# A change to a kernel

A Trainium2 kernel in raw Bass for eight cores. Each change is traced through the code before it is run; then its result is given, and at the end why.

## The inputs

From the reference program:

~~~python
D_MODEL = 1024
BATCH = 8
SEQ = 2048
DEPTH = 1
D_MIX = 2 * D_MODEL
D_A = D_MIX // 2
D_B = D_MIX - D_A
A_GROUPS = 8
A_GROUP_DIM = D_A // A_GROUPS
A_CHUNK = 128
B_HEADS = 4
B_DK = D_B // 2 // B_HEADS
B_DV = D_B // B_HEADS
B_GATE_RANK = 16
B_GATE_TAU = 16.0
B_CHUNK = 64
D_IN = 3 * D_A + 2 * B_HEADS * B_DK + 2 * D_B + B_GATE_RANK
EPS = 1e-6
def setup_inputs(seed: int = 0) -> dict:
    key = jax.random.key(seed)
    ks = jax.random.split(key, 13)
    f32 = jnp.float32
    nrm = lambda k, shp, sc: jax.random.normal(k, shp, f32) * sc
    return {
        "x": jax.random.normal(ks[0], (BATCH, SEQ, D_MODEL), f32),
        "pre_norm_g": 1.0 + nrm(ks[1], (DEPTH, D_MODEL), 0.02),
        "w_in": nrm(ks[2], (DEPTH, D_MODEL, D_IN), D_MODEL ** -0.5),
        "w_a2": nrm(ks[3], (DEPTH, B_GATE_RANK, B_HEADS * B_DK), B_GATE_RANK ** -0.5),
        "b_a2": nrm(ks[4], (DEPTH, B_HEADS * B_DK), 0.1),
        "a_ln_g": 1.0 + nrm(ks[5], (DEPTH, D_A), 0.02),
        "a_ln_b": nrm(ks[6], (DEPTH, D_A), 0.02),
        "a_w_s": nrm(ks[7], (DEPTH, A_GROUPS, A_CHUNK, A_CHUNK), A_CHUNK ** -0.5),
        "a_b_s": 1.0 + nrm(ks[8], (DEPTH, A_GROUPS, A_CHUNK), 0.02),
        "b_norm_g": 1.0 + nrm(ks[9], (DEPTH, D_B), 0.02),
        "w_out": nrm(ks[10], (DEPTH, D_MIX, D_MODEL), D_MIX ** -0.5),
        "post_norm_g": 1.0 + nrm(ks[11], (DEPTH, D_MODEL), 0.02),
    }
~~~

## The kernel

This version passes the check below.

~~~python
import math
import numpy as np
import concourse.bass as bass
import concourse.mybir as mybir
from concourse.bass_utils import run_bass_kernel_spmd
F32 = mybir.dt.float32
BF16 = mybir.dt.bfloat16
AF = mybir.ActivationFunctionType
ALU = mybir.AluOpType
D = 1024
SEQ = 2048
NT = SEQ // 128
D_IN = 6160
EPS = 1e-6
C_AU, C_AV, C_AG, C_Q, C_K, C_V, C_BG, C_LR = 0, 1024, 2048, 3072, 3584, 4096, 5120, 6144
WBLOCKS = [("lr", C_LR, 16), ("v0", C_V, 512), ("q", C_Q, 512), ("k", C_K, 512), ("v1", C_V + 512, 512),
           ("bg0", C_BG, 512), ("bg1", C_BG + 512, 512), ("av0", C_AV, 512), ("av1", C_AV + 512, 512),
           ("au0", C_AU, 512), ("au1", C_AU + 512, 512), ("ag0", C_AG, 512), ("ag1", C_AG + 512, 512)]
G = 4
K_ID, K_TRIL, K_END = 0, 128, 256
def host_consts():
    c = np.zeros((128, K_END), np.float32)
    c[:, K_ID:K_ID + 128] = np.eye(128, dtype=np.float32)
    j = np.arange(128)[:, None]
    i = np.arange(128)[None, :]
    c[:, K_TRIL:K_TRIL + 128] = (j <= i).astype(np.float32)
    return c
def relayout_w_in(w):
    w3 = w.reshape(8, 128, D_IN).transpose(1, 0, 2)
    parts = [w3[:, :, c0:c0 + n].reshape(128, 8 * n) for (k, c0, n) in WBLOCKS]
    return np.ascontiguousarray(np.concatenate(parts, axis=1))
def relayout_w_out(w):
    return np.ascontiguousarray(w.reshape(16, 128, 2, 512).transpose(1, 2, 0, 3)).reshape(128, 16 * D)
NB = 6
def list_of_uses(ntiles):
    uses = []
    uses += [("hT", 0), ("lr", 0), ("hT", 1), ("gl", 0), ("lr", 1), ("hT", 2), ("v0", 0), ("gl", 1), ("lr", 2), ("v0", 1), ("hT", 3),
             ("gl", 2), ("lr", 3), ("v0", 2), ("gl", 3), ("v0", 3)]
    uses += [("q", 0), ("q", 1), ("q", 2), ("q", 3), ("k", 0), ("k", 1), ("kdT", 0), ("sc", 0), ("k", 2), ("v1", 0), ("kdT", 1), ("sc", 1),
             ("k", 3), ("v1", 1), ("kdT", 2), ("sc", 2), ("v1", 2), ("kdT", 3), ("sc", 3), ("v1", 3)]
    for t in range(G):
        uses += [("bg0", t), ("bg1", t)]
        uses += [("Q", t - 1)] if t in (1, 2) else []
        uses += [("boT", t - 1)] if t else []
        uses += [("kv0", t), ("kv1", t)]
    uses += [("av0", 0), ("av1", 0), ("boT", G - 1), ("au0", 0), ("au1", 0)]
    for t in range(1, G):
        uses += [("av0", t), ("av1", t), ("sp0", t - 1), ("sp1", t - 1), ("ag0", t - 1), ("ag1", t - 1), ("au0", t), ("au1", t)]
    uses += [("sp0", G - 1), ("sp1", G - 1), ("hT", G), ("ag0", G - 1), ("ag1", G - 1), ("lr", G), ("gl", G)]
    for t in range(G, ntiles):
        more = t + 1 < ntiles
        uses += [("v0", t), ("v1", t), ("av0", t), ("av1", t)]
        uses += [("boT", t - 1)] if t > G else []
        uses += [("hT", t + 1)] if more else []
        uses += [("q", t), ("k", t), ("au0", t), ("au1", t)]
        uses += [("lr", t + 1)] if more else []
        uses += [("kdT", t), ("sc", t), ("sp0", t), ("sp1", t), ("bg0", t), ("bg1", t), ("kv0", t), ("kv1", t), ("ag0", t), ("ag1", t)]
        uses += [("gl", t + 1)] if more else []
    return uses + [("boT", ntiles - 1)]
def build_nc(ntiles=NT):
    nc = bass.Bass("TRN2", target_bir_lowering=False, dynamic_dma_scratch_size=4096)
    seq = ntiles * 128
    x = nc.dram_tensor("x", [seq, D], F32, kind="ExternalInput").ap()
    pre_g = nc.dram_tensor("pre_g", [128, 8], F32, kind="ExternalInput").ap()
    w_in = nc.dram_tensor("w_in", [128, 8 * D_IN], F32, kind="ExternalInput").ap()
    w_a2 = nc.dram_tensor("w_a2", [16, 512], F32, kind="ExternalInput").ap()
    b_a2 = nc.dram_tensor("b_a2", [1, 512], F32, kind="ExternalInput").ap()
    ln_g = nc.dram_tensor("ln_g", [128, 8], F32, kind="ExternalInput").ap()
    ln_b = nc.dram_tensor("ln_b", [1, D], F32, kind="ExternalInput").ap()
    w_s = nc.dram_tensor("w_s", [128, 1024], F32, kind="ExternalInput").ap()
    b_s = nc.dram_tensor("b_s", [1, 1024], F32, kind="ExternalInput").ap()
    bn_g = nc.dram_tensor("bn_g", [128, 8], F32, kind="ExternalInput").ap()
    w_out = nc.dram_tensor("w_out", [128, 16 * D], F32, kind="ExternalInput").ap()
    post_g = nc.dram_tensor("post_g", [1, D], F32, kind="ExternalInput").ap()
    consts = nc.dram_tensor("consts", [128, K_END], F32, kind="ExternalInput").ap()
    out = nc.dram_tensor("out", [seq, D], F32, kind="ExternalOutput").ap()
    LNS = math.log(128.0 ** -0.5)
    TAU = 1.0 / 16
    sb = nc.alloc_sbuf_tensor
    flat = lambda a: a[:, :, :].rearrange("p h t -> p (h t)")
    heads = lambda a: a.rearrange("p (h t) -> p h t", h=4)
    wi = {k: sb("wi_" + k, [128, 8, n], BF16) for (k, c0, n) in WBLOCKS}
    wreg = sb("wreg", [128, 8192], F32)
    wo = wreg[:, :].bitcast(BF16).rearrange("p (a c n) -> p a c n", a=2, c=16)
    cst = sb("cst", [128, K_END], F32)
    identb = sb("identb", [128, 128], BF16)
    wTb = sb("wTb", [128, 8, 128], BF16)
    Qsb = sb("Qsb", [128, 8, 128], F32)
    pgB = sb("pgB", [128, D], F32)
    gt = sb("gt", [128, 8], F32)
    bng = sb("bng", [128, 8], F32)
    lng = sb("lng", [128, 8], F32)
    wa2x = sb("wa2x", [32, 512], BF16)
    mhalf = sb("mhalf", [128, 4], F32)
    lns_t = sb("lns_t", [128, 1], F32)
    keep = sb("keep", [128, 4, 128], F32)
    xn = sb("xn", [128, D], F32)
    NX = 2
    xr = [sb(f"xr{i}", [128, D], F32) for i in range(NX)]
    hb = sb("hb", [128, D], BF16)
    hTs = [sb(f"hT{i}", [128, 8, 128], BF16) for i in range(G)]
    usg = sb("usg", [128, 2048], F32)
    uT = usg[:, 0:1024].rearrange("p (g t) -> p g t", g=8)
    sgT = usg[:, 1024:2048].rearrange("p (g t) -> p g t", g=8)
    vg = sb("vg", [128, D], F32)
    bo = sb("bo", [128, D], BF16)
    sgB = sb("sgB", [128, D], F32)
    vb = sb("vb", [128, D], BF16)
    lrx = sb("lrx", [32, 128], BF16)
    cs = sb("cs", [128, 512], F32)
    edk = sb("edk", [128, 3072], F32)
    EX = sb("EX", [128, G + 1, 4, 2], F32)
    qeT = sb("qeT", [128, 512], BF16)
    qfT = sb("qfT", [128, 256], BF16)
    keT = sb("keT", [128, 4, 128], BF16)
    kdT = sb("kdT", [128, 4, 128], BF16)
    kd = sb("kd", [128, 512], BF16)
    scT = sb("scT", [128, 512], BF16)
    St = sb("St", [128, 4, 256], F32)
    Sb = sb("Sb", [128, 4, 256], BF16)
    boT = sb("boT", [128, 8, 128], BF16)
    aoT = sb("aoT", [128, 8, 128], BF16)
    t2 = sb("t2", [128, D], F32)
    stx = sb("stx", [128, 4, 3], F32)
    stat = sb("stat", [128, 40], F32)
    bnst = sb("bnst", [128, 12], F32)
    pb = [nc.alloc_psum_tensor(f"pb{i}", [128, 512], F32) for i in range(NB)]
    po = nc.alloc_psum_tensor("po", [128, 1024], F32)
    words = lambda home, a, n: home[:, a:a + n]
    half = lambda home, a, n: home[:, a:a + n // 2].bitcast(BF16)
    X_HOME = (2048, 3072, 7168, 6144)
    xn_ = [words(wreg, X_HOME[t], 1024) if t < G else xn[:, :] for t in range(ntiles)]
    cs_ = [heads(words(wreg, 512 * t, 512) if t < G else cs[:, :]) for t in range(ntiles)]
    vb_ = [half(wreg, 2048 + 512 * t, 1024) if t < G else vb[:, :] for t in range(ntiles)]
    qeT_ = [heads(half(wreg, 4096 + 256 * t, 512) if t < G else qeT[:, :]) for t in range(ntiles)]
    scT_ = [heads(half(wreg, 5120 + 256 * t, 512) if t < G else scT[:, :]) for t in range(ntiles)]
    kd_ = [half(wreg, 6144 + 256 * t, 512) if t < G else kd[:, :] for t in range(ntiles)]
    qfT_ = [heads(half(wreg, 7168 + 128 * t, 256) if t < G else qfT[:, :]) for t in range(ntiles)]
    odd = lambda t: t < G and t % 2 == 1
    Eq_ = [heads(t2[:, 0:768] if odd(t) else edk[:, 0:768]) for t in range(ntiles)]
    Ek_ = [heads(sgB[:, :] if odd(t) else edk[:, 768:1792]) for t in range(ntiles)]
    dc_ = [heads(usg[:, 0:1280] if odd(t) else edk[:, 1792:3072]) for t in range(ntiles)]
    groups = lambda a: a.rearrange("p (g t) -> p g t", g=8)
    boT_ = [groups(half(edk, 512 * t, 1024)) if t < G - 1 else boT[:, :, :] for t in range(ntiles)]
    aoT_ = [groups(half(edk, 1536 + 512 * t, 1024)) if t < G - 1 else aoT[:, :, :] for t in range(ntiles)]
    EX_ = [EX[:, min(t, G)] for t in range(ntiles)]
    squares = (sgB[:, :], vb[:, :], flat(boT), flat(aoT))
    sq_ = [squares[t] if t < G else hb[:, :] for t in range(ntiles)]
    hb_ = [bo if t in (1, 3) else hb for t in range(ntiles)]
    vn = bo
    t1 = t2[:, :].rearrange("p (g t) -> p g t", g=8)
    wTf = uT
    lnbB = sgT
    te, ve, se, ge, sy = nc.tensor, nc.vector, nc.scalar, nc.gpsimd, nc.sync
    sem = nc.alloc_semaphore
    full = [sem(f"full_{i}") for i in range(NB)]
    ld_cst, ld_wT, ld_lnb, ld_bs = sem("ld_cst"), sem("ld_wT"), sem("ld_lnb"), sem("ld_bs")
    ld_gt, ld_bng, ld_lng, ld_pgB = sem("ld_gt"), sem("ld_bng"), sem("ld_lng"), sem("ld_pgB")
    ld_wa2, ld_ba2 = sem("ld_wa2"), sem("ld_ba2")
    ld_x = [sem(f"ld_x{i}") for i in range(G)]
    ld_xn = sem("ld_xn")
    ld_xr = [sem(f"ld_xr{i}") for i in range(NX)]
    st_out = [sem(f"st_out{i}") for i in range(NX)]
    ld_w = {k: sem("ld_w_" + k) for (k, c0, n) in WBLOCKS}
    ld_wo = [sem(f"ld_wo{i}") for i in range(2)]
    s_zero, s_cast, s_wTf, s_Q = sem("zeroed"), sem("casts"), sem("wT_masked"), sem("Q_halves")
    s_ssx, s_msx, s_rx, s_hb, s_hT = sem("ssx"), sem("msx"), sem("rx"), sem("hb"), sem("hT")
    s_lrx, s_eg, s_sp, s_cs, s_dc = sem("lrx"), sem("exp_gate"), sem("softplus"), sem("decay_sum"), sem("decay_diff")
    s_Eq, s_Ek, s_EX = sem("Eq"), sem("Ek"), sem("EX")
    s_v = [sem(f"v_half{i}") for i in range(2)]
    s_qe, s_ke, s_kdT, s_kd, s_sc = sem("qeT_qfT"), sem("keT"), sem("kdT"), sem("kd"), sem("scT")
    s_Sb, s_St = sem("Sb"), sem("St_heads")
    s_vg, s_bns, s_mv, s_lve = sem("v_gelu_halves"), sem("bn_stats"), sem("bn_mv"), sem("ln_var_eps")
    s_lr, s_nmr, s_vn = sem("ln_rstd"), sem("ln_shift"), sem("vn")
    s_u, s_sgB, s_sgT = sem("u_halves"), sem("sgB_halves"), sem("sgT_halves")
    s_t1, s_u1, s_ao = sem("t1_halves"), sem("u_t1"), sem("aoT")
    s_o, s_sso, s_mso, s_ro, s_bo, s_boT = sem("o_psum"), sem("sso"), sem("mso"), sem("ro"), sem("bo"), sem("boT")
    s_y, s_ssy, s_msy, s_ry, s_yn, s_out = sem("y_psum"), sem("ssy"), sem("msy"), sem("ry"), sem("yn"), sem("out_tile")
    uses = list_of_uses(ntiles)
    number = {u: n for n, u in enumerate(uses)}
    claimed = [0]
    def read_by(what, t):
        return {"Q": (s_Q, t + 1), "hT": (s_hT, t + 1), "lr": (s_lrx, t + 1), "gl": (s_eg, t + 1),
                "v0": (s_v[0], t + 1), "v1": (s_v[1], t + 1), "boT": (s_boT, t + 1),
                "av0": (s_vg, 2 * t + 1), "av1": (s_vg, 2 * t + 2), "q": (s_qe, t + 1), "k": (s_kdT, t + 1),
                "au0": (s_u, 2 * t + 1), "au1": (s_u, 2 * t + 2), "kdT": (s_kd, t + 1), "sc": (s_sc, t + 1),
                "sp0": (s_t1, 2 * t + 1), "sp1": (s_t1, 2 * t + 2), "bg0": (s_sgB, 2 * t + 1), "bg1": (s_sgB, 2 * t + 2),
                "kv0": (s_St, 4 * t + 2), "kv1": (s_St, 4 * t + 4), "ag0": (s_sgT, 2 * t + 1), "ag1": (s_sgT, 2 * t + 2)}[what]
    def claim(what, t):
        n = number[what, t]
        assert n == claimed[0], (what, t)
        claimed[0] += 1
        if n >= NB:
            signal, count = read_by(*uses[n - NB])
            te.wait_ge(signal, count)
        return pb[n % NB]
    def done(what, t):
        return full[number[what, t] % NB]
    def filled(engine, what, t):
        n = number[what, t]
        engine.wait_ge(full[n % NB], n // NB + 1)
        return pb[n % NB]
    def wait_x(engine, t):
        if t < G:
            engine.wait_ge(ld_x[t], 16)
        else:
            engine.wait_ge(ld_xn, 16 * (t - G + 1))
    def sp_program():
        def load_xn(t):
            if t > G:
                sy.wait_ge(s_hb, t)
            sy.dma_start(out=xn_[t], in_=x[t * 128:(t + 1) * 128, :]).then_inc(ld_x[t] if t < G else ld_xn, 16)
        def load_xr(t):
            if t >= NX:
                sy.wait_ge(st_out[t % NX], 16 * (t // NX))
            sy.dma_start(out=xr[t % NX][:, :], in_=x[t * 128:(t + 1) * 128, :]).then_inc(ld_xr[t % NX], 16)
        def store(t):
            sy.wait_ge(s_out, t + 1)
            sy.dma_start(out=out[t * 128:(t + 1) * 128, :], in_=xr[t % NX][:, :]).then_inc(st_out[t % NX], 16)
        load_xn(0)
        sy.dma_start(out=cst[:, :], in_=consts[:, :]).then_inc(ld_cst, 16)
        load_xn(1)
        sy.dma_start(out=gt[:, :], in_=pre_g[:, :]).then_inc(ld_gt, 16)
        load_xn(2)
        load_xn(3)
        sy.dma_start(out=vg[0:16, 0:512], in_=w_a2[:, :]).then_inc(ld_wa2, 16)
        sy.dma_start(out=vg[16:17, 0:512], in_=b_a2[:, :]).then_inc(ld_ba2, 16)
        sy.dma_start(out=bng[:, :], in_=bn_g[:, :]).then_inc(ld_bng, 16)
        sy.dma_start(out=lng[:, :], in_=ln_g[:, :]).then_inc(ld_lng, 16)
        sy.wait_ge(ld_w["v1"], 16)
        sy.wait_ge(s_Ek, G)
        sy.dma_start(out=flat(wTf), in_=w_s[:, :]).then_inc(ld_wT, 16)
        sy.dma_start(out=flat(lnbB), in_=ln_b.partition_broadcast(128)).then_inc(ld_lnb, 16)
        sy.dma_start(out=flat(Qsb), in_=b_s.partition_broadcast(128)).then_inc(ld_bs, 16)
        load_xn(G)
        sy.dma_start(out=pgB[:, :], in_=post_g.partition_broadcast(128)).then_inc(ld_pgB, 16)
        for t in range(NX):
            load_xr(t)
        load_xn(G + 1)
        for t in range(ntiles):
            store(t)
            if t + NX < ntiles:
                load_xr(t + NX)
            if t >= G - 2 and t + 4 < ntiles:
                load_xn(t + 4)
        for i in range(NX):
            sy.wait_ge(st_out[i], 16 * len(range(i, ntiles, NX)))
    def pe_program():
        def transposed_h(t):
            ptb = claim("hT", t)[:, :].bitcast(BF16).rearrange("p (c t) -> p c t", c=8)
            te.wait_ge(s_hb, t + 1)
            for c in range(8):
                ins = te.transpose(out=ptb[:, c, :], in_=hb_[t][:, c * 128:(c + 1) * 128], identity=identb[:, :])
            ins.then_inc(done("hT", t), 1)
        def by_token(what, t):
            hT = hTs[t % G]
            if t == 0:
                te.wait_ge(ld_w[what], 16)
            pt = claim(what, t)
            for c in range(8):
                ins = te.matmul(pt[:, :], lhsT=hT[:, c, :], rhs=wi[what][:, c, :], start=(c == 0), stop=(c == 7))
            ins.then_inc(done(what, t), 1)
        def by_feature(what, t):
            hT = hTs[t % G]
            if t == 0:
                te.wait_ge(ld_w[what], 16)
            pt = claim(what, t)
            for j in range(4):
                for c in range(8):
                    ins = te.matmul(pt[:, j * 128:(j + 1) * 128], lhsT=wi[what][:, c, j * 128:(j + 1) * 128],
                                    rhs=hT[:, c, :], start=(c == 0), stop=(c == 7))
            ins.then_inc(done(what, t), 1)
        def low_rank(t):
            hT = hTs[t % G]
            te.wait_ge(s_hT, t + 1)
            if t == 0:
                te.wait_ge(ld_w["lr"], 16)
            plr = claim("lr", t)
            for c in range(8):
                ins = te.matmul(plr[0:16, 0:128], lhsT=wi["lr"][:, c, :], rhs=hT[:, c, :], start=(c == 0), stop=(c == 7))
            ins.then_inc(done("lr", t), 1)
        def gate(t):
            pgl = claim("gl", t)
            te.wait_ge(s_lrx, t + 1)
            for h in range(4):
                ins = te.matmul(pgl[:, h * 128:(h + 1) * 128], lhsT=wa2x[0:17, h * 128:(h + 1) * 128], rhs=lrx[0:17, :], start=True, stop=True)
            ins.then_inc(done("gl", t), 1)
        def keys_and_scores(t):
            pktb = claim("kdT", t)[:, :].bitcast(BF16)
            te.wait_ge(s_kdT, t + 1)
            for h in range(4):
                ins = te.transpose(out=pktb[:, h * 128:(h + 1) * 128], in_=kdT[:, h, :], identity=identb[:, :])
            ins.then_inc(done("kdT", t), 1)
            psc = claim("sc", t)
            for h in range(4):
                te.matmul(psc[0:64, h * 128:(h + 1) * 128], lhsT=keT[:, h, 0:64], rhs=qeT_[t][:, h, :], start=True, stop=True)
            for h in range(4):
                ins = te.matmul(psc[64:128, h * 128 + 64:(h + 1) * 128], lhsT=keT[:, h, 64:128], rhs=qfT_[t][:, h, :], start=True, stop=True)
            ins.then_inc(done("sc", t), 1)
        def spatial(t):
            te.wait_ge(s_vn, t + 1)
            for i in range(2):
                pt = claim(f"sp{i}", t)
                for j in range(4):
                    g = 4 * i + j
                    ins = te.matmul(pt[:, j * 128:(j + 1) * 128], lhsT=vn[:, g * 128:(g + 1) * 128], rhs=wTb[:, g, :], start=True, stop=True)
                ins.then_inc(done(f"sp{i}", t), 1)
        def attend(t):
            te.wait_ge(s_sc, t + 1)
            te.wait_ge(s_v[0], t + 1)
            te.wait_ge(s_v[1], t + 1)
            if t >= G:
                te.wait_ge(s_yn, t)
            elif t > 0:
                te.wait_ge(s_bo, t)
            for h in range(4):
                hc = slice(h * 256, (h + 1) * 256)
                te.matmul(po[:, hc], lhsT=scT_[t][:, h, :], rhs=vb_[t][:, hc], start=(h % 2 == 0), stop=False, skip_group_check=True)
            te.wait_ge(s_Sb, t + 1)
            for h in range(4):
                ins = te.matmul(po[:, h * 256:(h + 1) * 256], lhsT=qeT_[t][:, h, :], rhs=Sb[:, h, :], start=False, stop=True, skip_group_check=True)
            ins.then_inc(s_o, 1)
            te.wait_ge(s_kd, t + 1)
            for i in range(2):
                pkv = claim(f"kv{i}", t)
                for h in (2 * i, 2 * i + 1):
                    ins = te.matmul(pkv[:, (h % 2) * 256:(h % 2 + 1) * 256], lhsT=kd_[t][:, h * 128:(h + 1) * 128],
                                    rhs=vb_[t][:, h * 256:(h + 1) * 256], start=True, stop=True)
                ins.then_inc(done(f"kv{i}", t), 1)
        def transposed_bo(t):
            pbtb = claim("boT", t)[:, :].bitcast(BF16).rearrange("p (c t) -> p c t", c=8)
            te.wait_ge(s_bo, t + 1)
            for c in range(8):
                ins = te.transpose(out=pbtb[:, c, :], in_=bo[:, c * 128:(c + 1) * 128], identity=identb[:, :])
            ins.then_inc(done("boT", t), 1)
        def output(t):
            if 0 < t < G:
                te.wait_ge(s_yn, t)
            te.wait_ge(s_ao, t + 1)
            for hh in range(2):
                if t == 0:
                    te.wait_ge(ld_wo[hh], 16)
                for fc in range(16):
                    if hh == 0 and fc == 8:
                        te.wait_ge(s_boT, max(t + 1, G))
                    lh = aoT_[t][:, fc, :] if fc < 8 else boT_[t][:, fc - 8, :]
                    ins = te.matmul(po[:, hh * 512:(hh + 1) * 512], lhsT=lh, rhs=wo[:, hh, fc, :], start=(fc == 0), stop=(fc == 15))
            ins.then_inc(s_y, 1)
        def constant_part(i):
            if i == 0:
                te.wait_ge(s_wTf, 1)
                te.wait_ge(ld_lnb, 16)
            pt = claim("Q", i)
            for j in range(4):
                g = 4 * i + j
                ins = te.matmul(pt[:, j * 128:(j + 1) * 128], lhsT=lnbB[:, g, :], rhs=wTf[:, g, :], start=True, stop=True)
            ins.then_inc(done("Q", i), 1)
        te.wait_ge(s_cast, 1)
        te.wait_ge(s_zero, 2)
        transposed_h(0)
        low_rank(0)
        transposed_h(1)
        te.wait_ge(s_cast, 2)
        gate(0)
        low_rank(1)
        transposed_h(2)
        by_token("v0", 0)
        gate(1)
        low_rank(2)
        by_token("v0", 1)
        transposed_h(3)
        gate(2)
        low_rank(3)
        by_token("v0", 2)
        gate(3)
        by_token("v0", 3)
        for t in range(G):
            by_feature("q", t)
        by_feature("k", 0)
        by_feature("k", 1)
        keys_and_scores(0)
        by_feature("k", 2)
        by_token("v1", 0)
        keys_and_scores(1)
        by_feature("k", 3)
        by_token("v1", 1)
        keys_and_scores(2)
        by_token("v1", 2)
        keys_and_scores(3)
        by_token("v1", 3)
        for t in range(G):
            by_token("bg0", t)
            by_token("bg1", t)
            if t in (1, 2):
                constant_part(t - 1)
            if t > 0:
                transposed_bo(t - 1)
            attend(t)
        by_token("av0", 0)
        by_token("av1", 0)
        transposed_bo(G - 1)
        by_feature("au0", 0)
        by_feature("au1", 0)
        for t in range(1, G):
            by_token("av0", t)
            by_token("av1", t)
            spatial(t - 1)
            by_feature("ag0", t - 1)
            by_feature("ag1", t - 1)
            by_feature("au0", t)
            by_feature("au1", t)
        output(0)
        spatial(G - 1)
        transposed_h(G)
        by_feature("ag0", G - 1)
        by_feature("ag1", G - 1)
        low_rank(G)
        output(1)
        gate(G)
        for t in range(G, ntiles):
            more = t + 1 < ntiles
            by_token("v0", t)
            by_token("v1", t)
            if t == G:
                output(2)
            by_token("av0", t)
            by_token("av1", t)
            if t > G:
                transposed_bo(t - 1)
            output(t - 1)
            if more:
                transposed_h(t + 1)
            by_feature("q", t)
            by_feature("k", t)
            by_feature("au0", t)
            by_feature("au1", t)
            if more:
                low_rank(t + 1)
            keys_and_scores(t)
            spatial(t)
            by_token("bg0", t)
            by_token("bg1", t)
            attend(t)
            by_feature("ag0", t)
            by_feature("ag1", t)
            if more:
                gate(t + 1)
        transposed_bo(ntiles - 1)
        output(ntiles - 1)
    def act_program():
        def square_x(t):
            wait_x(se, t)
            se.activation(out=sq_[t], in_=xn_[t], func=AF.Square, accum_out=stx[:, t % 4, 0:1]).then_inc(s_ssx, 1)
        def copy_lr(t):
            plr = filled(se, "lr", t)
            se.copy(out=lrx[0:16, :], in_=plr[0:16, 0:128]).then_inc(s_lrx, 1)
        def log_decay(t):
            pgl = filled(se, "gl", t)
            se.activation(out=flat(cs_[t]), in_=pgl[:, :], func=AF.Exp, scale=-1.0).then_inc(s_eg, 1)
            se.wait_ge(s_eg, t + 1)
            se.activation(out=flat(cs_[t]), in_=flat(cs_[t]), func=AF.Ln, bias=1.0).then_inc(s_sp, 1)
        def decays_q(t):
            se.wait_ge(s_dc, t + 1)
            if 2 <= t < G:
                se.wait_ge(s_qe, t - 1)
            se.activation(out=Eq_[t], in_=dc_[t][:, :, 0:192], func=AF.Exp, scale=-TAU, bias=lns_t[:, 0:1]).then_inc(s_Eq, 1)
        def decays_k(t):
            if 2 <= t < G:
                se.wait_ge(s_kdT, t - 1)
            se.activation(out=Ek_[t], in_=dc_[t][:, :, 64:320], func=AF.Exp, scale=TAU).then_inc(s_Ek, 1)
            if t > G:
                se.wait_ge(s_St, 4 * t)
            se.activation(out=EX_[t], in_=cs_[t][:, :, 31::96], func=AF.Exp, scale=-TAU).then_inc(s_EX, 1)
        def copy_v(hh, t):
            pt = filled(se, f"v{hh}", t)
            se.copy(out=vb_[t][:, hh * 512:(hh + 1) * 512], in_=pt[:, :]).then_inc(s_v[hh], 1)
        def gelu_v(t):
            for hh in range(2):
                pt = filled(se, f"av{hh}", t)
                if hh == 0 and 0 < t <= G:
                    se.wait_ge(s_vn, t)
                se.activation(out=vg[:, hh * 512:(hh + 1) * 512], in_=pt[:, :], func=AF.Gelu).then_inc(s_vg, 1)
        def norm_v(t):
            se.wait_ge(s_vg, 2 * t + 2)
            se.wait_ge(s_lr, t + 1)
            se.wait_ge(s_nmr, t + 1)
            se.activation(out=vn[:, :], in_=vg[:, :], func=AF.Identity, scale=stat[:, 11:12], bias=stat[:, 12:13]).then_inc(s_vn, 1)
        def gelu_u(t):
            for hh in range(2):
                pt = filled(se, f"au{hh}", t)
                if hh == 0 and t > 0:
                    se.wait_ge(s_ao, t)
                se.activation(out=uT[:, hh * 4:(hh + 1) * 4, :].rearrange("p g t -> p (g t)"), in_=pt[:, :], func=AF.Gelu).then_inc(s_u, 1)
        def silu_b(t):
            for hh in range(2):
                pt = filled(se, f"bg{hh}", t)
                if hh == 0 and t > 0:
                    se.wait_ge(s_bo, t)
                se.activation(out=sgB[:, hh * 512:(hh + 1) * 512], in_=pt[:, :], func=AF.Silu).then_inc(s_sgB, 1)
        def square_o(t):
            se.wait_ge(s_o, t + 1)
            if 0 < t < G:
                se.wait_ge(s_boT, t)
            for h in range(4):
                ins = se.activation(out=bo[:, h * 256:(h + 1) * 256], in_=po[:, h * 256:(h + 1) * 256], func=AF.Square, accum_out=stat[:, 16 + h:17 + h])
            ins.then_inc(s_sso, 1)
        def silu_a(t):
            for hh in range(2):
                pt = filled(se, f"ag{hh}", t)
                se.activation(out=sgT[:, hh * 4:(hh + 1) * 4, :].rearrange("p g t -> p (g t)"), in_=pt[:, :], func=AF.Silu).then_inc(s_sgT, 1)
        def square_y(t):
            se.wait_ge(s_y, t + 1)
            if t < G:
                se.wait_ge(s_u1, 3 if t == 0 else 4)
                if t > 0:
                    se.wait_ge(s_out, t)
            se.activation(out=t2[:, :], in_=po[:, :], func=AF.Square, accum_out=stat[:, 32:33]).then_inc(s_ssy, 1)
        se.wait_ge(s_zero, 1)
        se.activation(out=stat[:, 39:40], in_=mhalf[:, 0:1], func=AF.Exp)
        for t in range(G):
            square_x(t)
        se.wait_ge(s_zero, 2)
        copy_lr(0)
        log_decay(0)
        copy_lr(1)
        log_decay(1)
        copy_v(0, 0)
        copy_lr(2)
        log_decay(2)
        copy_v(0, 1)
        copy_lr(3)
        log_decay(3)
        copy_v(0, 2)
        decays_q(0)
        decays_k(0)
        copy_v(0, 3)
        decays_q(1)
        decays_k(1)
        decays_q(2)
        decays_q(3)
        decays_k(2)
        decays_k(3)
        se.wait_ge(s_Ek, G)
        for t in range(G):
            copy_v(1, t)
        square_x(G)
        for t in range(G):
            silu_b(t)
            square_o(t)
        gelu_v(0)
        norm_v(0)
        gelu_u(0)
        for t in range(1, G):
            gelu_v(t)
            silu_a(t - 1)
            norm_v(t)
            gelu_u(t)
        square_y(0)
        silu_a(G - 1)
        copy_lr(G)
        square_y(1)
        log_decay(G)
        for t in range(G, ntiles):
            more = t + 1 < ntiles
            copy_v(0, t)
            copy_v(1, t)
            if more:
                square_x(t + 1)
            if t == G:
                square_y(2)
            decays_q(t)
            decays_k(t)
            gelu_v(t)
            norm_v(t)
            square_y(t - 1)
            gelu_u(t)
            if more:
                copy_lr(t + 1)
            silu_b(t)
            square_o(t)
            silu_a(t)
            if more:
                log_decay(t + 1)
        square_y(ntiles - 1)
    def dve_program():
        def mean_x(t):
            ve.wait_ge(s_ssx, t + 1)
            ve.tensor_scalar(out=stx[:, t % 4, 1:2], in0=stx[:, t % 4, 0:1], scalar1=1.0 / D, scalar2=EPS, op0=ALU.mult, op1=ALU.add).then_inc(s_msx, 1)
        def scale_x(t):
            ve.wait_ge(s_rx, t + 1)
            ve.tensor_scalar(out=hb_[t][:, :], in0=xn_[t], scalar1=stx[:, t % 4, 2:3], scalar2=None, op0=ALU.mult).then_inc(s_hb, 1)
        def take_hT(t):
            ptb = filled(ve, "hT", t)[:, :].bitcast(BF16).rearrange("p (c t) -> p c t", c=8)
            ve.tensor_tensor(out=hTs[t % G][:, :, :], in0=ptb, in1=gt[:, :].unsqueeze(2).to_broadcast([128, 8, 128]), op=ALU.mult).then_inc(s_hT, 1)
        def sum_decays(t):
            ve.wait_ge(s_sp, t + 1)
            ve.tensor_tensor_scan(out=flat(cs_[t]), data0=flat(keep), data1=flat(cs_[t]), initial=0.0,
                                  op0=ALU.mult, op1=ALU.add).then_inc(s_cs, 1)
        def take_q(t):
            pq = filled(ve, "q", t)
            ve.wait_ge(s_Eq, t + 1)
            ve.tensor_tensor(out=qeT_[t].rearrange("p h (b t) -> p h b t", b=2), in0=pq[:, :].rearrange("p (h b t) -> p h b t", h=4, b=2),
                             in1=Eq_[t][:, :, 0:128].rearrange("p h (b t) -> p h b t", b=2)[:, :, ::-1, :], op=ALU.mult)
            ve.tensor_tensor(out=qfT_[t], in0=pq[:, :].rearrange("p (h t) -> p h t", h=4)[:, :, 64:128], in1=Eq_[t][:, :, 128:192], op=ALU.mult).then_inc(s_qe, 1)
        def take_k(t):
            pk3 = filled(ve, "k", t)[:, :].rearrange("p (h t) -> p h t", h=4)
            ve.wait_ge(s_Ek, t + 1)
            ve.tensor_tensor(out=keT[:, :, :], in0=pk3, in1=Ek_[t][:, :, 0:128], op=ALU.mult).then_inc(s_ke, 1)
            ve.tensor_tensor(out=kdT[:, :, :], in0=pk3, in1=Ek_[t][:, :, 128:256], op=ALU.mult).then_inc(s_kdT, 1)
        def take_kd(t):
            pktb = filled(ve, "kdT", t)[:, :].bitcast(BF16)
            ve.tensor_copy(out=kd_[t], in_=pktb[:, 0:512]).then_inc(s_kd, 1)
        def take_scores(t):
            psc = filled(ve, "sc", t)[:, :].rearrange("p (h t) -> p h t", h=4)
            ve.tensor_tensor(out=scT_[t][0:64, :, :], in0=psc[0:64, :, :], in1=cst[0:64, K_TRIL:K_TRIL + 128].unsqueeze(1).to_broadcast([64, 4, 128]), op=ALU.mult)
            ve.tensor_tensor(out=scT_[t][64:128, :, 64:128], in0=psc[64:128, :, 64:128],
                             in1=cst[64:128, K_TRIL + 64:K_TRIL + 128].unsqueeze(1).to_broadcast([64, 4, 64]), op=ALU.mult).then_inc(s_sc, 1)
        def update_state(t):
            if t > 0:
                ve.wait_ge(s_St, 4 * t)
            ve.wait_ge(s_Sb, t + 1)
            for h in range(4):
                pkv = filled(ve, f"kv{h // 2}", t)
                ve.scalar_tensor_tensor(out=St[:, h, :], in0=St[:, h, :], scalar=EX_[t][:, h, 1:2], in1=pkv[:, (h % 2) * 256:(h % 2 + 1) * 256],
                                        op0=ALU.mult, op1=ALU.add).then_inc(s_St, 1)
        def normed_o(t):
            ve.wait_ge(s_sso, t + 1)
            ve.tensor_scalar(out=stat[:, 20:24], in0=stat[:, 16:20], scalar1=1.0 / 256, scalar2=EPS, op0=ALU.mult, op1=ALU.add).then_inc(s_mso, 1)
            ve.wait_ge(s_ro, t + 1)
            ve.wait_ge(s_sgB, 2 * t + 2)
            for h in range(4):
                ins = ve.scalar_tensor_tensor(out=bo[:, h * 256:(h + 1) * 256], in0=po[:, h * 256:(h + 1) * 256], scalar=stat[:, 24 + h:25 + h],
                                              in1=sgB[:, h * 256:(h + 1) * 256], op0=ALU.mult, op1=ALU.mult)
            ins.then_inc(s_bo, 1)
        def take_boT(t):
            pbtb = filled(ve, "boT", t)[:, :].bitcast(BF16).rearrange("p (c t) -> p c t", c=8)
            ve.tensor_tensor(out=boT_[t], in0=pbtb, in1=bng[:, :].unsqueeze(2).to_broadcast([128, 8, 128]), op=ALU.mult).then_inc(s_boT, 1)
        def stats_v(t):
            ve.wait_ge(s_vg, 2 * t + 1)
            ve.bn_stats(out=bnst[:, 0:6], in_=vg[:, 0:512])
            ve.wait_ge(s_vg, 2 * t + 2)
            ve.bn_stats(out=bnst[:, 6:12], in_=vg[:, 512:1024]).then_inc(s_bns, 1)
            ve.wait_ge(s_bns, t + 1)
            ve.bn_aggr(out=stat[:, 8:10], in_=bnst[:, :]).then_inc(s_mv, 1)
            ve.wait_ge(s_mv, t + 1)
            ve.tensor_scalar(out=stat[:, 10:11], in0=stat[:, 9:10], scalar1=EPS, scalar2=None, op0=ALU.add).then_inc(s_lve, 1)
            ve.wait_ge(s_lr, t + 1)
            ve.scalar_tensor_tensor(out=stat[:, 12:13], in0=stat[:, 8:9], scalar=-1.0, in1=stat[:, 11:12], op0=ALU.mult, op1=ALU.mult).then_inc(s_nmr, 1)
        def gate_sum(t, outs):
            if outs > 0:
                ve.wait_ge(s_out, outs)
            if 0 < t <= G:
                ve.wait_ge(s_u1, t)
            for i in range(2):
                pt = filled(ve, f"sp{i}", t)
                for j in range(4):
                    g = 4 * i + j
                    ins = ve.scalar_tensor_tensor(out=t1[:, g, :], in0=pt[:, j * 128:(j + 1) * 128], scalar=lng[:, g:g + 1], in1=Qsb[:, g, :],
                                                  op0=ALU.mult, op1=ALU.add)
                ins.then_inc(s_t1, 1)
        def mean_y(t):
            ve.wait_ge(s_ssy, t + 1)
            ve.tensor_scalar(out=stat[:, 33:34], in0=stat[:, 32:33], scalar1=1.0 / D, scalar2=EPS, op0=ALU.mult, op1=ALU.add).then_inc(s_msy, 1)
        def normed_y(t):
            ve.wait_ge(s_ry, t + 1)
            ve.scalar_tensor_tensor(out=t2[:, :], in0=po[:, :], scalar=stat[:, 34:35], in1=pgB[:, :], op0=ALU.mult, op1=ALU.mult).then_inc(s_yn, 1)
        ve.wait_ge(ld_cst, 16)
        ve.tensor_copy(out=identb[:, :], in_=cst[:, K_ID:K_ID + 128]).then_inc(s_cast, 1)
        mean_x(0)
        scale_x(0)
        mean_x(1)
        ve.wait_ge(ld_gt, 16)
        take_hT(0)
        scale_x(1)
        mean_x(2)
        ve.wait_ge(ld_wa2, 16)
        ve.wait_ge(ld_ba2, 16)
        ve.tensor_copy(out=wa2x[0:17, :], in_=vg[0:17, 0:512]).then_inc(s_cast, 1)
        scale_x(2)
        take_hT(1)
        mean_x(3)
        scale_x(3)
        take_hT(2)
        ve.wait_ge(s_zero, 4)
        sum_decays(0)
        take_hT(3)
        for t in range(1, G):
            sum_decays(t)
        take_q(0)
        take_q(1)
        take_q(2)
        take_k(0)
        take_q(3)
        ve.wait_ge(s_zero, 6)
        for t in range(G):
            if t > 0:
                take_k(t)
            take_kd(t)
            take_scores(t)
        mean_x(G)
        scale_x(G)
        ve.wait_ge(ld_bng, 16)
        ve.wait_ge(ld_bs, 16)
        for t in range(G):
            if t in (1, 2):
                i = t - 1
                pt = filled(ve, "Q", i)
                qi = flat(Qsb)[:, i * 512:(i + 1) * 512]
                ve.tensor_tensor(out=qi, in0=pt[:, :], in1=qi, op=ALU.add).then_inc(s_Q, 1)
            if t > 0:
                take_boT(t - 1)
            update_state(t)
            normed_o(t)
        take_boT(G - 1)
        stats_v(0)
        ve.wait_ge(ld_lng, 16)
        for t in range(1, G):
            gate_sum(t - 1, 0)
            stats_v(t)
        ve.wait_ge(ld_pgB, 16)
        mean_y(0)
        normed_y(0)
        gate_sum(G - 1, 1)
        take_hT(G)
        mean_y(1)
        normed_y(1)
        for t in range(G, ntiles):
            more = t + 1 < ntiles
            sum_decays(t)
            if more:
                mean_x(t + 1)
            if t == G:
                mean_y(2)
                normed_y(2)
            else:
                take_boT(t - 1)
            if more:
                scale_x(t + 1)
            stats_v(t)
            if more:
                take_hT(t + 1)
            mean_y(t - 1)
            take_q(t)
            normed_y(t - 1)
            take_k(t)
            take_kd(t)
            take_scores(t)
            gate_sum(t, t)
            update_state(t)
            normed_o(t)
        take_boT(ntiles - 1)
        mean_y(ntiles - 1)
        normed_y(ntiles - 1)
    def pool_program():
        def load_weights(keys):
            for (k, c0, n) in WBLOCKS:
                if k in keys:
                    ge.dma_start(out=wi[k][:, :, :].rearrange("p c n -> p (c n)"), in_=w_in[:, 8 * offset[k]:8 * (offset[k] + n)],
                                 max_dma_last_dim=8192).then_inc(ld_w[k], 16)
        def root_x(t):
            ge.wait_ge(s_msx, t + 1)
            ge.tensor_tensor(out=stx[:, t % 4, 2:3], in0=stx[:, t % 4, 1:2], in1=mhalf[:, 0:1], op=ALU.pow).then_inc(s_rx, 1)
        def decay_differences(t):
            ge.wait_ge(s_cs, t + 1)
            if t == G:
                ge.wait_ge(s_y, G - 1)
            if t > G:
                ge.wait_ge(s_Ek, t)
            elif 2 <= t < G:
                ge.wait_ge(s_Ek, t - 1)
            for (c0, a, b, ref) in ((0, 64, 128, 31), (64, 0, 64, 31), (128, 64, 128, 95), (192, 0, 128, 127)):
                ins = ge.tensor_tensor(out=dc_[t][:, :, c0:c0 + b - a], in0=cs_[t][:, :, a:b], in1=cs_[t][:, :, ref:ref + 1].to_broadcast([128, 4, b - a]), op=ALU.subtract)
            ins.then_inc(s_dc, 1)
        def scaled_state(t):
            ge.wait_ge(s_EX, t + 1)
            if t > 0:
                ge.wait_ge(s_St, 4 * t)
                ge.wait_ge(s_o, t)
            for h in range(4):
                ins = ge.tensor_scalar(out=Sb[:, h, :], in0=St[:, h, :], scalar1=EX_[t][:, h, 0:1], scalar2=1.0, op0=ALU.mult, op1=ALU.mult)
            ins.then_inc(s_Sb, 1)
        def root_v(t):
            ge.wait_ge(s_lve, t + 1)
            ge.tensor_tensor(out=stat[:, 11:12], in0=stat[:, 10:11], in1=mhalf[:, 0:1], op=ALU.pow).then_inc(s_lr, 1)
        def root_o(t):
            ge.wait_ge(s_mso, t + 1)
            ge.tensor_tensor(out=stat[:, 24:28], in0=stat[:, 20:24], in1=mhalf[:, 0:4], op=ALU.pow).then_inc(s_ro, 1)
        def gated_u(t):
            ge.wait_ge(s_u, 2 * t + 2)
            ge.wait_ge(s_t1, 2 * t + 2)
            ge.tensor_tensor(out=uT[:, :, :], in0=uT[:, :, :], in1=t1, op=ALU.mult).then_inc(s_u1, 1)
        def gated_a(t):
            ge.wait_ge(s_u1, t + 1)
            ge.wait_ge(s_sgT, 2 * t + 2)
            ge.tensor_tensor(out=aoT_[t], in0=uT[:, :, :], in1=sgT[:, :, :], op=ALU.mult).then_inc(s_ao, 1)
        def root_y(t):
            ge.wait_ge(s_msy, t + 1)
            ge.tensor_tensor(out=stat[:, 34:35], in0=stat[:, 33:34], in1=mhalf[:, 0:1], op=ALU.pow).then_inc(s_ry, 1)
        def add_y(t):
            ge.wait_ge(s_yn, t + 1)
            ge.wait_ge(ld_xr[t % NX], 16 * (t // NX + 1))
            ge.tensor_tensor(out=xr[t % NX][:, :], in0=xr[t % NX][:, :], in1=t2[:, :], op=ALU.add).then_inc(s_out, 1)
        offset, columns = {}, 0
        for (k, c0, n) in WBLOCKS:
            offset[k] = columns
            columns += n
        ge.memset(mhalf[:, :], -0.5).then_inc(s_zero, 1)
        ge.memset(lns_t[:, :], LNS)
        ge.memset(lrx[:, :], 1.0).then_inc(s_zero, 1)
        ge.memset(keep[:, :, :], 1.0).then_inc(s_zero, 1)
        ge.wait_ge(s_zero, 3)
        ge.memset(keep[:, :, 0:1], 0.0).then_inc(s_zero, 1)
        ge.memset(wreg[:, 5120:6144], 0.0).then_inc(s_zero, 1)
        ge.memset(scT[:, :], 0.0).then_inc(s_zero, 1)
        ge.wait_ge(ld_x[0], 16)
        load_weights(("lr", "v0"))
        root_x(0)
        load_weights(("q",))
        root_x(1)
        root_x(2)
        load_weights(("k",))
        root_x(3)
        load_weights(("v1", "bg0", "bg1"))
        decay_differences(0)
        decay_differences(1)
        load_weights(("av0", "av1", "au0", "au1", "ag0", "ag1"))
        decay_differences(2)
        decay_differences(3)
        ge.memset(St[:, :, :], 0.0).then_inc(s_zero, 1)
        ge.wait_ge(ld_wT, 16)
        tril = cst[:, K_TRIL:K_TRIL + 128].unsqueeze(1).to_broadcast([128, 8, 128])
        ge.tensor_tensor(out=wTb[:, :, :], in0=wTf[:, :, :], in1=tril, op=ALU.mult)
        ge.tensor_tensor(out=wTf[:, :, :], in0=wTf[:, :, :], in1=tril, op=ALU.mult).then_inc(s_wTf, 1)
        root_x(G)
        ge.wait_ge(s_zero, 7)
        scaled_state(0)
        for t in range(G):
            root_o(t)
            if t + 1 < G:
                scaled_state(t + 1)
        ge.wait_ge(s_St, 4 * G)
        for hh in range(2):
            ge.dma_start(out=wo[:, hh, :, :].rearrange("p c n -> p (c n)"), in_=w_out[:, hh * 8192:(hh + 1) * 8192], max_dma_last_dim=8192).then_inc(ld_wo[hh], 16)
        root_v(0)
        for t in range(1, G):
            gated_u(t - 1)
            root_v(t)
            gated_a(t - 1)
        root_y(0)
        add_y(0)
        gated_u(G - 1)
        gated_a(G - 1)
        root_y(1)
        add_y(1)
        for t in range(G, ntiles):
            if t == G:
                root_y(2)
                add_y(2)
            decay_differences(t)
            if t + 1 < ntiles:
                root_x(t + 1)
            scaled_state(t)
            root_v(t)
            root_y(t - 1)
            add_y(t - 1)
            gated_u(t)
            root_o(t)
            gated_a(t)
        root_y(ntiles - 1)
        add_y(ntiles - 1)
    sp_program()
    pe_program()
    act_program()
    dve_program()
    pool_program()
    return nc
_CACHE = {}
def kernel(x, pre_norm_g, w_in, w_a2, b_a2, a_ln_g, a_ln_b, a_w_s, a_b_s, b_norm_g, w_out, post_norm_g):
    f = lambda a: np.ascontiguousarray(np.asarray(a, dtype=np.float32))
    pc = lambda v: np.ascontiguousarray(v.reshape(8, 128).T)
    x = f(x)
    B = x.shape[0]
    if "nc" not in _CACHE:
        _CACHE["nc"] = build_nc()
    nc = _CACHE["nc"]
    shared = dict(
        pre_g=pc(f(pre_norm_g)[0]), w_in=relayout_w_in(f(w_in)[0]), w_a2=f(w_a2)[0], b_a2=f(b_a2)[0].reshape(1, 512),
        ln_g=pc(f(a_ln_g)[0]), ln_b=f(a_ln_b)[0].reshape(1, D), w_s=np.ascontiguousarray(f(a_w_s)[0].transpose(2, 0, 1)).reshape(128, 1024), b_s=f(a_b_s)[0].reshape(1, 1024),
        bn_g=pc(f(b_norm_g)[0]), w_out=relayout_w_out(f(w_out)[0]), post_g=f(post_norm_g)[0].reshape(1, D), consts=host_consts(),
    )
    in_maps = [dict(shared, x=x[i]) for i in range(B)]
    res = run_bass_kernel_spmd(nc, in_maps, core_ids=list(range(B)))
    return np.stack([r["out"] for r in res.results], axis=0).astype(np.float32)
~~~

## The check

Each version is built for the chip and then run in the instruction-level simulator with its race detector on. The run must end, and the outputs must be finite and agree with the reference within bounds. A version can fail by a data race, a semaphore race, a deadlock, NaN or inf, wrong values, a read of memory that it has not written, or a refusal by the build. The simulator fills memory that was never written with NaN and refuses most reads of bytes that still belong to an earlier tile.

## Change 1, to the kernel above

~~~diff
--- before.py
+++ after.py
@@ -50,11 +50,9 @@
     for t in range(G, ntiles):
         more = t + 1 < ntiles
         uses += [("v0", t), ("v1", t), ("av0", t), ("av1", t)]
-        uses += [("boT", t - 1)] if t > G else []
-        uses += [("hT", t + 1)] if more else []
         uses += [("q", t), ("k", t), ("au0", t), ("au1", t)]
         uses += [("lr", t + 1)] if more else []
-        uses += [("kdT", t), ("sc", t), ("sp0", t), ("sp1", t), ("bg0", t), ("bg1", t), ("kv0", t), ("kv1", t), ("ag0", t), ("ag1", t)]
+        uses += [("sc", t), ("sp0", t), ("sp1", t), ("bg0", t), ("bg1", t), ("kv0", t), ("kv1", t), ("ag0", t), ("ag1", t)]
         uses += [("gl", t + 1)] if more else []
     return uses + [("boT", ntiles - 1)]
 def build_nc(ntiles=NT):
@@ -163,6 +161,7 @@
     st_out = [sem(f"st_out{i}") for i in range(NX)]
     ld_w = {k: sem("ld_w_" + k) for (k, c0, n) in WBLOCKS}
     ld_wo = [sem(f"ld_wo{i}") for i in range(2)]
+    ld_hT, ld_boT, ld_kd = sem("hT_transposed"), sem("boT_transposed"), sem("kd_transposed")
     s_zero, s_cast, s_wTf, s_Q = sem("zeroed"), sem("casts"), sem("wT_masked"), sem("Q_halves")
     s_ssx, s_msx, s_rx, s_hb, s_hT = sem("ssx"), sem("msx"), sem("rx"), sem("hb"), sem("hT")
     s_lrx, s_eg, s_sp, s_cs, s_dc = sem("lrx"), sem("exp_gate"), sem("softplus"), sem("decay_sum"), sem("decay_diff")
@@ -237,12 +236,27 @@
         for t in range(NX):
             load_xr(t)
         load_xn(G + 1)
-        for t in range(ntiles):
+        for t in range(2):
             store(t)
-            if t + NX < ntiles:
-                load_xr(t + NX)
-            if t >= G - 2 and t + 4 < ntiles:
-                load_xn(t + 4)
+            load_xr(t + NX)
+        for t in range(G, ntiles):
+            if t > G:
+                sy.wait_ge(s_bo, t)
+                sy.dma_start_transpose(out=boT_[t - 1], in_=bo[:, :]).then_inc(ld_boT, 16)
+            if t + 1 < ntiles:
+                sy.wait_ge(s_hb, t + 2)
+                sy.dma_start_transpose(out=hTs[(t + 1) % G][:, :, :], in_=hb[:, :]).then_inc(ld_hT, 16)
+            if t + 2 < ntiles:
+                load_xn(t + 2)
+            if t == G:
+                store(2)
+                load_xr(4)
+            sy.wait_ge(s_kdT, t + 1)
+            sy.dma_start_transpose(out=kd[:, :].rearrange("p (h d) -> p h d", h=4), in_=flat(kdT)).then_inc(ld_kd, 16)
+            store(t - 1)
+            if t + 1 < ntiles:
+                load_xr(t + 1)
+        store(ntiles - 1)
         for i in range(NX):
             sy.wait_ge(st_out[i], 16 * len(range(i, ntiles, NX)))
     def pe_program():
@@ -286,11 +300,12 @@
                 ins = te.matmul(pgl[:, h * 128:(h + 1) * 128], lhsT=wa2x[0:17, h * 128:(h + 1) * 128], rhs=lrx[0:17, :], start=True, stop=True)
             ins.then_inc(done("gl", t), 1)
         def keys_and_scores(t):
-            pktb = claim("kdT", t)[:, :].bitcast(BF16)
             te.wait_ge(s_kdT, t + 1)
-            for h in range(4):
-                ins = te.transpose(out=pktb[:, h * 128:(h + 1) * 128], in_=kdT[:, h, :], identity=identb[:, :])
-            ins.then_inc(done("kdT", t), 1)
+            if t < G:
+                pktb = claim("kdT", t)[:, :].bitcast(BF16)
+                for h in range(4):
+                    ins = te.transpose(out=pktb[:, h * 128:(h + 1) * 128], in_=kdT[:, h, :], identity=identb[:, :])
+                ins.then_inc(done("kdT", t), 1)
             psc = claim("sc", t)
             for h in range(4):
                 te.matmul(psc[0:64, h * 128:(h + 1) * 128], lhsT=keT[:, h, 0:64], rhs=qeT_[t][:, h, :], start=True, stop=True)
@@ -320,7 +335,10 @@
             for h in range(4):
                 ins = te.matmul(po[:, h * 256:(h + 1) * 256], lhsT=qeT_[t][:, h, :], rhs=Sb[:, h, :], start=False, stop=True, skip_group_check=True)
             ins.then_inc(s_o, 1)
-            te.wait_ge(s_kd, t + 1)
+            if t < G:
+                te.wait_ge(s_kd, t + 1)
+            else:
+                te.wait_ge(ld_kd, 16 * (t - G + 1))
             for i in range(2):
                 pkv = claim(f"kv{i}", t)
                 for h in (2 * i, 2 * i + 1):
@@ -336,6 +354,8 @@
         def output(t):
             if 0 < t < G:
                 te.wait_ge(s_yn, t)
+            if t >= G:
+                te.wait_ge(s_bo, t + 1)
             te.wait_ge(s_ao, t + 1)
             for hh in range(2):
                 if t == 0:
@@ -425,11 +445,7 @@
                 output(2)
             by_token("av0", t)
             by_token("av1", t)
-            if t > G:
-                transposed_bo(t - 1)
             output(t - 1)
-            if more:
-                transposed_h(t + 1)
             by_feature("q", t)
             by_feature("k", t)
             by_feature("au0", t)
@@ -590,7 +606,11 @@
             ve.wait_ge(s_rx, t + 1)
             ve.tensor_scalar(out=hb_[t][:, :], in0=xn_[t], scalar1=stx[:, t % 4, 2:3], scalar2=None, op0=ALU.mult).then_inc(s_hb, 1)
         def take_hT(t):
-            ptb = filled(ve, "hT", t)[:, :].bitcast(BF16).rearrange("p (c t) -> p c t", c=8)
+            if t <= G:
+                ptb = filled(ve, "hT", t)[:, :].bitcast(BF16).rearrange("p (c t) -> p c t", c=8)
+            else:
+                ve.wait_ge(ld_hT, 16 * (t - G))
+                ptb = hTs[t % G][:, :, :]
             ve.tensor_tensor(out=hTs[t % G][:, :, :], in0=ptb, in1=gt[:, :].unsqueeze(2).to_broadcast([128, 8, 128]), op=ALU.mult).then_inc(s_hT, 1)
         def sum_decays(t):
             ve.wait_ge(s_sp, t + 1)
@@ -633,7 +653,11 @@
                                               in1=sgB[:, h * 256:(h + 1) * 256], op0=ALU.mult, op1=ALU.mult)
             ins.then_inc(s_bo, 1)
         def take_boT(t):
-            pbtb = filled(ve, "boT", t)[:, :].bitcast(BF16).rearrange("p (c t) -> p c t", c=8)
+            if G <= t < ntiles - 1:
+                ve.wait_ge(ld_boT, 16 * (t - G + 1))
+                pbtb = boT_[t]
+            else:
+                pbtb = filled(ve, "boT", t)[:, :].bitcast(BF16).rearrange("p (c t) -> p c t", c=8)
             ve.tensor_tensor(out=boT_[t], in0=pbtb, in1=bng[:, :].unsqueeze(2).to_broadcast([128, 8, 128]), op=ALU.mult).then_inc(s_boT, 1)
         def stats_v(t):
             ve.wait_ge(s_vg, 2 * t + 1)
@@ -743,7 +767,6 @@
             take_q(t)
             normed_y(t - 1)
             take_k(t)
-            take_kd(t)
             take_scores(t)
             gate_sum(t, t)
             update_state(t)
~~~

### Trace

1. The diff, hunk by hunk.
 - `list_of_uses`: for t >= G the claims ("boT", t-1), ("hT", t+1) and ("kdT", t) go. The rotation over the 6 banks `pb` changes.
 - New semaphores `ld_hT`, `ld_boT`, `ld_kd`.
 - `sp_program`: stores 0 and 1 stand alone. A loop t = 4..15 then issues three DMA transposes: `bo` to `boT`, `hb` to `hTs[(t+1)%4]`, `kdT` to `kd`. `load_xn`, `store` and `load_xr` are re-placed among them.
 - `keys_and_scores`: no PE transposes for t >= G.
 - `attend`: waits on `ld_kd` instead of `s_kd` for t >= G.
 - `output`: a new wait on `s_bo`.
 - PE loop: `transposed_bo(t - 1)` and `transposed_h(t + 1)` go.
 - `take_hT`, `take_boT`: scale in place in SBUF after the DMA. DVE loop: `take_kd(t)` goes.

2. Claims. Does the list still follow PE's order? For t >= 4 the list reads v0 v1 av0 av1 q k au0 au1 lr(t+1) sc sp0 sp1 bg0 bg1 kv0 kv1 ag0 ag1 gl(t+1). PE calls exactly those in that order; `output` claims nothing. Tile 15 drops lr and gl, and the final boT is claimed by `transposed_bo(15)`. The assert holds. No call remains for the removed keys: `take_hT` uses `filled` only for t <= 4, `take_boT` only for t < 4 and t = 15.

3. Can a claim wait for something later? The use six places back, in a middle trip:
 - v0←bg1(t-1), v1←kv0, av0←kv1, av1←ag0, q←ag1 (all t-1), k←gl(t).
 - au0←v0, au1←v1, lr←av0, sc←av1, sp0←q, sp1←k, bg0←au0, bg1←au1.
 - kv0←lr (`copy_lr(t+1)`, before `silu_b(t)` on ACT), kv1←sc, ag0←sp0, ag1←sp1, gl←bg0.
 In the last trip sc←av0, sp0←av1, sp1←q, bg0←k, bg1←au0, kv0←au1, kv1←sc, boT←bg0. Each reader runs before it needs the claiming matmul, so no cycle arises here.

4. The hT transpose at trip t. Is its source ready? `sy.wait_ge(s_hb, t + 2)` is met by `scale_x(t+1)`, which writes `hb`. Who may overwrite `hb` during the read? `scale_x(t+2)` follows `take_hT(t+1)` on DVE, and that waits `ld_hT` at 16*(t+1-G): 16 for tile 5, 176 for tile 15; eleven DMAs are issued. ACT's `square_x(t+2)` also writes `hb` through `sq_`. It follows `copy_v(0, t+1)`, hence PE's v0(t+1), which follows `low_rank(t+1)` with its `s_hT` wait. Closed.

5. Its target: can PE still be reading `hTs[(t+1)%4]` for tile t-3? At t = 4 the target is hTs[1]. `s_hb` 6 comes after `normed_y(2)`, whose chain ry, msy, ssy, s_y 3 leads back to `output(2)`, after PE's ag1(1). At t = 5, `scale_x(6)` follows `take_boT(4)`, which follows `s_bo` 5, `s_o` 5, and so `attend(4)`, long after ag1(2). At t = 7, hTs[0] was last read by ag1(4), before `attend(6)`. The Trainium skill page on TensorE states that matmuls start and complete in program order, so these semaphores cover the earlier reads. The in-place gt product precedes `s_hT`, which `low_rank` waits for.

6. The boT transpose. Source `bo`: `sy.wait_ge(s_bo, t)` follows `normed_o(t-1)`. `vn = bo`, so does `norm_v(t)` overwrite it mid-read? `norm_v(t)` waits `s_nmr`, t+1, raised in `stats_v(t)`, which DVE runs after `take_boT(t-1)` waited `ld_boT` >= 16*(t-G). Closed. `square_o(t)` is later on ACT.
 Target `boT`: read by `output(t-2)`, which PE runs before `attend(t-1)`, whose `s_o` leads to `s_bo` t. Closed. Counts: tile 4 waits 16, tile 14 waits 176; DMAs run t = 5..15, eleven.

7. `po`. `transposed_bo(t-1)` used to make PE wait on `s_bo` before `output(t-1)` overwrote `po`. Is that lost? The new `te.wait_ge(s_bo, t + 1)` in `output(t)` stands before the first matmul, even before the aoT half. `output(3)` runs in trip 4 after the earlier `transposed_bo(3)` had waited. Closed.

8. kd. Source `kdT`: SP waits `s_kdT`, t+1. The next `take_k` writes `kdT` only after `update_state(t)`, which needs the kv banks, and PE fills these after `ld_kd` >= 16*(t-G+1). Target `kd`: last read by kv(t-1), which `update_state(t-1)` waited for before `take_k(t)`. Tiles below 4 use `wreg`, so t = 4 has no earlier reader. Twelve DMAs; the last wait is 192. Layout: column h*128+p of `flat(kdT)` is token p of head h, so block h of `kd` gets tokens on partitions and features along the row, which `lhsT=kd_[t][:, h*128...]` expects. No remaining wait asks `s_kd` above 4.

9. The removed PE waits in `keys_and_scores`: `s_kdT` is still waited before the scores. `keT` is rewritten by `take_k(t+1)` after `take_scores(t)`. Closed.

10. SP's single order, searched for a cycle. Trip 4: `s_hb` 6, `load_xn(6)`, then `store(2)` on `s_out` 3. `add_y(2)` needs ld_xr[0] at 32, from `load_xr(2)` already issued after `store(0)`. Then `s_kdT` 5: `take_k(4)` needs `normed_y(3)`, `output(3)` and `ry(3)`, none needing later SP work. `store(3)` needs `add_y(3)` with `load_xr(3)`, issued. Trip 5: `s_bo` 5 needs kv(4), whose DMA is issued, and `gate_sum(4, 4)` on `s_out` 4. Middle trip: `add_y(t-1)` needs `load_xr(t-1)`, issued at the end of trip t-2; for t = 5 it was after `store(2)`. `square_x(t+1)` needs `load_xn(t+1)`, issued in trip t-1. At t = 15 no hT and no loads remain, then `store(14)`, `store(15)`. No cycle.

11. Could increments of two DMAs mix on one semaphore? Each next transpose on `ld_hT`, `ld_boT` or `ld_kd` is issued after a DVE signal that itself follows a full-count wait on the previous one (steps 4, 6, 8). `load_xn(t+2)` follows `s_hb` t+2, so `ld_xn` advances one load at a time too. Closed.

12. Legality. Of the DMA page's constraints these are met: issued from SP, bf16, 128 partitions, SBUF target, no accumulate. Two transposing streams in flight corrupt each other, but all three come from SP, which that page counts as one stream. There is no remote traffic. That `dma_start_transpose` takes a [128, 8, 128] output for a [128, 1024] input as blocks of 128 columns is not stated by the Trainium skill; the shapes agree with that reading. The in-place DVE products have equal output and input addresses, both operands start at partition 0, and the dtypes are bf16 and fp32. No SBUF buffer is added.

13. Weighing. Each removed handshake has a replacement, and the ordering of the aliased `bo`/`vn` and `hb`/`sq_` survives through DVE order. The riskiest access is the DMA read of `bo` against `norm_v(t)`, closed by `ve.wait_ge(ld_boT, 16 * (t - G + 1))` ahead of `stats_v`. The remaining doubt is the transpose's blocked 3-D output. The forecast is a pass.

Verdict before the run: it passes the check (chance of passing: 80 in 100).

### Result

The version passed the check.

## Why change 1 passed

A near version failed with a data race:

~~~text
PsumBankConflict: PSUM bank conflict (core 0): PE WRITE(po) and the earlier DVE READ(po) both use PSUM bank 6, partitions 0-31, and nothing orders them: the earlier instruction is DVE instruction #181 and engine PE is only synchronized with DVE instructions through #179.
[cut]
~~~

From that version to this one:

~~~diff
--- before.py
+++ after.py
@@ -355,4 +355,6 @@
             if 0 < t < G:
                 te.wait_ge(s_yn, t)
+            if t >= G:
+                te.wait_ge(s_bo, t + 1)
             te.wait_ge(s_ao, t + 1)
             for hh in range(2):
~~~

The easiest place to break was `po`. For tiles from G on, `normed_o(t)` reads `po[:, h * 256:(h + 1) * 256]` on DVE, and `output(t)` then overwrites `po`. Before the change PE was ordered behind that read by `te.wait_ge(s_bo, t + 1)` inside `transposed_bo(t)`, called just before `output(t)`. The change removes that call from the PE loop, and with it the wait. The wait of `output` on `s_ao` does not replace it: `gated_a(t)` comes after `root_o(t)`, which waits only for `s_mso`, raised before the four `po` reads. The `s_yn` wait applies only for `0 < t < G`.

The line that keeps order is the added `if t >= G: te.wait_ge(s_bo, t + 1)`. `s_bo` is raised by the last `po` read of `normed_o(t)`.

The near version differs only by lacking that wait. Its message names a PE write of `po` against an earlier DVE read of `po` in bank 6, with PE synchronized with DVE only through #179 while the read is #181. That fits a `normed_o` read against `output`; the tile is not named. The rule comes from the message, and the Trainium skill's PSUM page agrees: two engines on one bank and quadrant must be kept apart by a semaphore.

The trace in hindsight. The forecast was right. Step 7 decided it: it asked whether `po` lost its wait and closed it with the added `s_bo` wait, the very lines the near version lacks.

The entries of step 3 stand up to a recount. For "ag1←sp1", six places before ag1 in the printed order sp0 sp1 bg0 bg1 kv0 kv1 ag0 ag1 stands sp1, so that entry holds; recounting the others, v0←bg1, k←gl, kv0←lr and boT←bg0 (in the last trip) hold too.

The doubt left in step 12, the blocked [128, 8, 128] transpose output, rested on a guess; the pass settles it for the builder and simulator. Its behaviour on a chip is not run.

To carry over. When a change removes a PE block that carried a wait, check which later PSUM overwrite relied on that wait, and that a replacement waits for the last read of the bank rather than for an earlier signal of the same chain.
